# A change to a kernel

A Trainium2 kernel in Tile. Each change is traced through the code before it is run; then its result is given, and at the end why.

## The inputs

From the reference program:

~~~python
D_MODEL = 1024
BATCH = 1
SEQ = 256
DEPTH = 1
CHUNK = 64
CONV_DIM = D_MODEL
CONV_WIDTH = 31
GLA_HEADS = 4
GLA_DK = D_MODEL // 2
GLA_DV = D_MODEL
GLA_HK = GLA_DK // GLA_HEADS
GLA_HV = GLA_DV // GLA_HEADS
GATE_RANK = 16
GATE_TAU = 16.0
N_GROUPS = 8
EXPERTS_PER_GROUP = 8
N_EXPERTS = N_GROUPS * EXPERTS_PER_GROUP
TOP_K = 2
D_EXPERT = D_MODEL // 2
MOE_BLOCK = 128
LN_EPS = 1e-5
RMS_EPS = 1e-6
DEEPNORM_ALPHA = (2.0 * DEPTH) ** 0.25
DEEPNORM_BETA = (8.0 * DEPTH) ** -0.25
IN_SPLITS = (CONV_DIM, CONV_DIM, GLA_DK, GLA_DK, GLA_DV, GLA_DV, GATE_RANK, D_MODEL, D_MODEL)
D_IN_PROJ = sum(IN_SPLITS)
PLE_DIM = 256
EPS = 1e-6
LRU_WIDTH = 1024
LRU_BLOCKS = 8
LRU_BLOCK = LRU_WIDTH // LRU_BLOCKS
LRU_CONV = 4
LRU_C = 8.0
N_HEADS = 8
HEAD_DIM = 128
N_KV_HEADS = 2
GROUP = N_HEADS // N_KV_HEADS
ATTN_WIDTH = N_HEADS * HEAD_DIM
KV_WIDTH = N_KV_HEADS * HEAD_DIM
IDX_HEADS = 8
IDX_DIM = 64
TOPK_MAX = 256
Q_BLOCK = 128
N_BUCKETS = 32
MAX_DISTANCE = 128
D_FF = 3072
def setup_inputs(seed=0):
    out = dict(first_inputs(seed))
    for name, value in second_inputs(seed + 1).items():
        if name != "x":
            out[name + "_2"] = value
    return out
def setup_inputs(seed=0):
    import zlib
    import numpy as np
    out = dict(_drawn_inputs(seed))
    spreads = {}
    factors = {'b_in': 3.885,
     'conv_b': 3.681,
     'conv_ln_g': 2.86,
     'conv_ln_b': 5.34,
     'b_conv_out': 4.132,
     'b_gate_up': 3.554,
     'gla_norm_g': 3.708,
     'b_router_group': 6.873,
     'b_router_expert': 7.423,
     'lru_conv_b_2': 4.165,
     'lru_ba_2': 64.0,
     'lru_bx_2': 43.147,
     'q_norm_2': 8.0,
     'k_norm_2': 8.0,
     'ffn_conv_b_2': 8.0,
     'ple_norm_2': 7.568}
    for name, (base, spread) in spreads.items():
        noise = np.random.default_rng([zlib.crc32(name.encode()), seed]).standard_normal(out[name].shape)
        drawn = base * np.exp(spread * noise) if base else spread * noise
        out[name] = __import__('jax').numpy.asarray(drawn.astype(out[name].dtype))
    for name, factor in factors.items():
        out[name] = (out[name] * factor).astype(out[name].dtype)
    return out
~~~

## The kernel

This version passes the check below. Parts that the changes do not touch are left out, as marked.

~~~python
import math
from contextlib import ExitStack
import numpy as np
import concourse.bass as bass
import concourse.tile as tile
from concourse import mybir
F32 = mybir.dt.float32
F32R = mybir.dt.float32r
I32 = mybir.dt.int32
U32 = mybir.dt.uint32
AF = mybir.ActivationFunctionType
ALU = mybir.AluOpType
AX = mybir.AxisListType
PSUM = bass.MemoryType.PSUM
T = 256
D = 1024
P = 128
KC = D // P
NT = T // P
# ... lines 20 to 23 left out
N_EXP = 64
CAP = 32
# ... lines 26 to 39 left out
VEC = {}
ROW = {}
CON = {}
# ... lines 43 to 59 left out
NCON = _pack(CON, [("ident", 128), ("sl", 128), ("su", 128), ("cind", 2), ("iota", 64), ("causal", 128), ("buck", 384)])
# ... lines 61 to 65 left out
def consts():
# ... lines 67 to 71 left out
    put("ident", np.eye(P))
# ... lines 73 to 84 left out
def layout(inp):
# ... lines 86 to 109 left out
    wm = np.empty((N_EXP, 6, P, 2, 1024), np.float32)
    wm[:, 0:4, :, :, 0:512] = g["w1"][0].reshape(N_EXP, 4, 2, P, 512).transpose(0, 1, 3, 2, 4)
    wm[:, 0:4, :, :, 512:1024] = g["w3"][0].reshape(N_EXP, 4, 2, P, 512).transpose(0, 1, 3, 2, 4)
    wm[:, 4:6] = g["w2"][0].reshape(N_EXP, 4, P, 2, 512).transpose(0, 3, 2, 1, 4).reshape(N_EXP, 2, P, 2, 1024)
    out["wm"] = wm.reshape(N_EXP, 6, P, 2048)
# ... lines 115 to 142 left out
    row = {
        "b_k": b1("k"), "b_v": b1("v"), "b_out": g["b_out"][0],
        "ln1_g": g["ln1_g"][0], "ln1_b": g["ln1_b"][0],
        "ln2_g": g["ln2_g"][0], "ln2_b": g["ln2_b"][0],
        "mix_norm": g["mix_norm_2"][0], "ffn_norm": g["ffn_norm_2"][0], "ple_norm": g["ple_norm_2"][0],
        "b_rt": np.concatenate([g["b_router_group"][0], g["b_router_expert"][0]]),
# ... lines 149 to 152 left out
def nop():
    pass
class Builder:
    def __init__(self, tc, I, ctx, probe=None):
        self.tc, self.nc, self.I = tc, tc.nc, I
# ... lines 158 to 161 left out
        self.after, self.ready = None, []
        pool = lambda **k: ctx.enter_context(tc.tile_pool(**k))
        self.cpool = pool(name="cpool", bufs=1)
        self.ring = pool(name="ring", bufs=N_RING[0])
# ... lines 166 to 174 left out
    def nm(self, s):
        self.n += 1
        return f"{s}_{self.n}"
    def t(self, pool, shape, tag, dt=F32, bufs=None):
        kw = {} if bufs is None else {"bufs": bufs}
        return pool.tile(shape, dt, tag=tag, name=self.nm(tag), **kw)
    def ps(self):
        return self.t(self.psum, [P, 512], "ps")
    def v(self, name, i=0, n=1):
        o, _ = VEC[name]
        return self.vec[:, o + i:o + i + n]
    def c(self, name):
        o, n = CON[name]
        return self.con[:, o:o + n]
    def row(self, pool, name, tag=None, n=None, bufs=None):
        o, w = ROW[name]
        t = self.t(pool, [P, w], tag or name, bufs=bufs)
        self.nc.sync.dma_start(t, self.I["row"][0:1, o:o + w].to_broadcast([P, w]))
        return t
    def spread_row(self, t, name):
        nc = self.nc
        o, w = ROW[name]
        nc.scalar.dma_start(t[0:1, :], self.I["row"][0:1, o:o + w])
        def part(c):
            ps = self.ps()
            nc.tensor.matmul(ps, self.ones[0:1, :], t[0:1, c:c + 512], start=True, stop=True)
            nc.scalar.copy(t[:, c:c + 512], ps)
        return [lambda c=c: part(c) for c in range(0, w, 512)]
    def load_gain(self, name):
        o, w = ROW[name]
        self.nc.sync.dma_start(self.gain, self.I["row"][0:1, o:o + w].to_broadcast([P, w]))
    def load(self, src, pool=None):
        w = self.t(pool or self.ring, [P, 2048], "w")
        self.nc.sync.dma_start(w, src)
        return w
    def next_w(self):
# ... lines 211 to 213 left out
        return self.load(self.W[self.wi - 1])
    def pump(self, n=None):
        if n is None:
# ... lines 217 to 221 left out
        for _ in range(min(n, len(self.bg))):
            self.bg.pop(0)()
    def split(self, src, shape, pool, tag="hl"):
# ... lines 225 to 228 left out
        for i in range(n):
            ks = slice(i * shape[1] // n, (i + 1) * shape[1] // n)
            nc.scalar.copy(hi[:, ks], src[:, ks])
            with self.tc.issue_after(self.after.ins) if self.after is not None else ExitStack():
# ... lines 233 to 235 left out
    def split_psum(self, hi, lo, ps):
        self.nc.scalar.copy(hi, ps)
        return self.nc.vector.tensor_tensor(lo, ps, hi.bitcast(F32), ALU.subtract)
    def proj_T(self, n, xh, xl, evac, j0=0):
        nc = self.nc
        for j in range(j0, j0 + n):
# ... lines 242 to 244 left out
            for m in range(2):
                o = ps[:, m, :]
                ms = slice(m * P, (m + 1) * P)
# ... lines 248 to 255 left out
    def proj_tok(self, nk, xh, xl, evac):
        nc = self.nc
        pss = [self.ps() for _ in range(NT)]
        for kg in range(nk):
            w = self.next_w().rearrange("p (k c) -> p k c", k=4)
            hi, lo = self.split(w, [P, 4, 512], self.hl)
            for t in range(NT):
                ts = slice(t * P, (t + 1) * P)
# ... lines 264 to 281 left out
    def norm_gain(self, st, t, y, out, g):
# ... lines 283 to 287 left out
        for c in range(2):
            cs = slice(c * 512, (c + 1) * 512)
            r = nc.vector.scalar_tensor_tensor(out[:, cs], y[c], mv[:, 0:1], g[:, cs], ALU.subtract, ALU.mult)
        return rs, r
    def norm_end(self, out, rs, b):
        for c in range(2):
            cs = slice(c * 512, (c + 1) * 512)
            self.nc.vector.scalar_tensor_tensor(out[:, cs], out[:, cs], rs, b[:, cs], ALU.mult, ALU.add)
    def setup(self):
        nc, I = self.nc, self.I
# ... lines 298 to 300 left out
        self.xt = self.t(self.ring, [P, KC, T], "w")
        for h in range(2):
            hs = slice(4 * h, 4 * h + 4)
            nc.sync.dma_start(self.xt[:, hs, :], I["xT"].rearrange("p (k t) -> p k t", k=KC)[:, hs, :])
        w = self.t(self.ring, [P, 2048], "w")
        for h in range(2):
            nc.sync.dma_start(w[:, h * 1024:(h + 1) * 1024], I["w1"][0][:, h * 1024:(h + 1) * 1024])
# ... lines 308 to 310 left out
        nc.sync.dma_start(self.wsm, I["wsm"].rearrange("p (k c) -> p k c", k=KC))
        nc.sync.dma_start(self.vec, I["vec"])
        nc.sync.dma_start(self.con, I["con"])
        nc.sync.dma_start(self.rel, I["rel"])
        o, n = ROW["b_rt"]
        self.b_rt = self.t(cp, [P, n], "b_rt")
        nc.sync.dma_start(self.b_rt[0:1, :], I["row"][0:1, o:o + n])
    def block1(self):
        nc, I, tc = self.nc, self.I, self.tc
        self.W, self.wi = I["w1"], 0
        ident = self.c("ident")
        with ExitStack() as es:
# ... lines 323 to 326 left out
            s = self.s1 = self.moe_ctx.enter_context(tc.tile_pool(name="s1", bufs=5))
            self.g8 = self.moe_ctx.enter_context(tc.tile_pool(name="g8", bufs=4))
# ... lines 329 to 332 left out
            def q4(shape):
                if not rest:
                    w = self.t(self.g8, [P, 2, 1024], "w")
# ... lines 336 to 341 left out
            for h in range(2):
                hs = slice(4 * h, 4 * h + 4)
                nc.scalar.copy(xh[:, hs, :], xtv[:, hs, :])
                nc.vector.tensor_tensor(xl[:, hs, :], xtv[:, hs, :], xh[:, hs, :].bitcast(F32), ALU.subtract)
            gup = self.t(g4, [P, 513], "gup")
            nc.sync.dma_start(gup, I["gup"])
# ... lines 348 to 386 left out
            self.fg += [nop] * 5 + [dec0] + [nop] * 6 + [dec1, nop, dec2, nop, dec3, dec4]
            u = s8([P, 8, T])
            acc = self.t(self.pa, [P, 8, T], "w")
            cw = VEC["conv_w"][0]
            def tap(m, j):
                wj = self.vec[:, cw + m * CW + j:cw + m * CW + j + 1]
                d = CW - 1 - j
                a = acc[:, m, d:]
# ... lines 395 to 431 left out
            for c in range(2):
                cs = slice(c * 512, (c + 1) * 512)
# ... lines 434 to 436 left out
            def state(n):
                t, r = n // 2, (n % 2) * 64
                st = q4([P, 4, 256])
                for hp in range(2):
                    ps = self.ps()
                    for i in range(2):
                        h = 2 * hp + i
                        nc.tensor.matmul(ps[:, i * 256:(i + 1) * 256], kt[r:r + 64, t, h * P:(h + 1) * P],
                                         vt[r:r + 64, t, h * 256:(h + 1) * 256], start=True, stop=True, tile_position=(r, 0))
                    if n == 0:
                        nc.scalar.copy(st[:, 2 * hp:2 * hp + 2, :], ps.rearrange("p (i v) -> p i v", i=2))
                        continue
# ... lines 449 to 453 left out
            def outs(t):
                ssq = self.t(self.small, [P, 4], "ssq")
                for hp in range(2):
                    ps = self.ps()
                    pso[t, hp] = ps
                    for i in range(2):
                        h = 2 * hp + i
                        for b in range(2):
                            n = 2 * t + b
                            nc.tensor.matmul(ps[b * 64:(b + 1) * 64, i * 256:(i + 1) * 256], qt[:, h, n * 64:(n + 1) * 64],
                                             states[n][:, h, :], start=True, stop=True, tile_position=(0, b * 64))
# ... lines 465 to 469 left out
            def outT(t, hp):
# ... lines 471 to 475 left out
                for i in range(4):
                    nc.tensor.transpose(ps[:, i * P:(i + 1) * P], og[:, i * P:(i + 1) * P], ident)
                fs, ts = slice(4 * hp, 4 * hp + 4), slice(t * P, (t + 1) * P)
# ... lines 479 to 483 left out
            def gate(b0):
                sg = [q4([P, 4, T]) for _ in range(2)]
# ... lines 486 to 491 left out
            self.early = [self.load(I["wm"][0, 0], s), self.load(I["wm"][0, 1], self.pb)]
# ... lines 493 to 497 left out
            self.probe("conv", acc)
            zs = []
            self.conv_norm(acc, s8, q4, g4, zs)
# ... lines 501 to 506 left out
            self.early += [self.load(I["wm"][0, 2 + j], p) for j, p in enumerate((s, s, self.g8))]
            mh, ml = self.t(late, [P, 8, T], "m", F32R), self.t(late, [P, 8, T], "m", F32R)
            def ev_c(j, o):
                sv = sga[j // 2][:, 2 * (j % 2):2 * (j % 2) + 2, :]
                js = slice(2 * j, 2 * j + 2)
# ... lines 512 to 516 left out
                nc.scalar.copy(mh[:, js, :], sv)
                nc.vector.tensor_tensor(ml[:, js, :], sv, mh[:, js, :].bitcast(F32), ALU.subtract)
            self.proj_T(4, zh, zl, ev_c)
            self.early.append(self.load(I["wm"][0, 5], self.pa))
# ... lines 521 to 523 left out
            nc.sync.dma_start(x1, I["x"].rearrange("p (t d) -> p t d", t=NT))
            self.load_gain("b_out")
            ln = self.t(s, [P, 2 * D], "w")
            for i, n in enumerate(("ln1_g", "ln1_b")):
                o, w = ROW[n]
                nc.sync.dma_start(ln[:, i * D:(i + 1) * D], I["row"][0:1, o:o + w].to_broadcast([P, w]))
# ... lines 530 to 537 left out
            def rbias0():
# ... lines 539 to 542 left out
                nc.scalar.copy(self.b_rt[0:1, :], ps[0:1, :72])
            def rbias1():
                ps = self.ps()
                nc.tensor.matmul(ps[:, :72], self.ones[0:1, :], self.b_rt[0:1, :], start=True, stop=True)
                nc.scalar.copy(self.b_rt, ps[:, :72])
            self.fg += [rbias0, nop, rbias1]
# ... lines 549 to 552 left out
    def conv_norm(self, acc, s8, q4, g4, zs):
        nc = self.nc
        bc = lambda v: v.rearrange("p (o t) -> p o t", o=1).to_broadcast([P, 4, T])
        mean, diag = self.t(g4, [P, T], "mean"), self.t(g4, [P, NT, P], "diag")
        pv, rstd = [], []
        def n1():
            ps = self.ps()
            for m in range(8):
                nc.tensor.matmul(ps[:, :T], self.ones, acc[:, m, :], start=(m == 0), stop=(m == 7))
            nc.scalar.mul(mean, ps[:, :T], 1.0 / D)
            pv.extend([self.ps(), self.ps()])
        def n2(h):
            hs = slice(4 * h, 4 * h + 4)
            nc.vector.tensor_tensor(acc[:, hs, :], acc[:, hs, :], bc(mean), ALU.subtract)
            sq = q4([P, 4, T])
            nc.scalar.activation(sq, acc[:, hs, :], AF.Square)
# ... lines 569 to 572 left out
        def n3():
            for t in range(NT):
                rs = self.t(self.small, [P, 1], "crs")
                self.rpow(rs, pv[t][:, 0:1], 1.0 / D, LN_EPS)
                nc.vector.tensor_scalar(diag[:, t, :], self.c("ident"), rs, None, ALU.mult)
# ... lines 578 to 582 left out
        def n4(h):
            zh, zl = zs
            hs = slice(4 * h, 4 * h + 4)
            nc.vector.tensor_tensor(acc[:, hs, :], acc[:, hs, :], bc(rstd[0]), ALU.mult)
            for m in range(4 * h, 4 * h + 4):
                nc.scalar.activation(acc[:, m, :], acc[:, m, :], AF.Silu, bias=self.v("cln_b", m), scale=self.v("cln_g", m))
            nc.scalar.copy(zh[:, hs, :], acc[:, hs, :])
            nc.vector.tensor_tensor(zl[:, hs, :], acc[:, hs, :], zh[:, hs, :].bitcast(F32), ALU.subtract)
        self.fg += [n1, lambda: n2(0), lambda: n2(1), n3, n3b, lambda: n4(0), lambda: n4(1)]
    def route(self, q, al, pool):
        nc = self.nc
        ident = self.c("ident")
# ... lines 595 to 604 left out
        nc.scalar.mul(al[:, 0, :], ident, ALPHA)
# ... lines 606 to 608 left out
        for t in range(NT):
            r, last = self.norm_gain(st, t, [x1[:, t, c * 512:(c + 1) * 512] for c in range(2)], x1[:, t, :], g)
            rs.append(r)
            ts = slice(t * P, (t + 1) * P)
            for h in range(2):
                ps = self.ps()
                for i in range(4):
                    f = 4 * h + i
                    nc.tensor.transpose(ps[:, i * P:(i + 1) * P], x1[:, t, f * P:(f + 1) * P], ident)
                nc.scalar.copy(x1T[:, 4 * h:4 * h + 4, ts], ps.rearrange("p (i t) -> p i t", i=4))
# ... lines 619 to 622 left out
        with self.tc.issue_after(last.ins):
            for t in range(NT):
                nc.vector.scalar_tensor_tensor(lg[:, t, :], pl[t][:, :72], rs[t], self.b_rt, ALU.mult, ALU.add)
            for t in range(NT):
                self.norm_end(x1[:, t, :], rs[t], b)
        self.probe("x1", x1)
        self.acc = [[self.ps() for _ in range(2)] for _ in range(NT)]
        def acc0(t):
            for c in range(2):
                nc.tensor.matmul(self.acc[t][c], al[:, t, :], x1[:, t, c * 512:(c + 1) * 512], start=True, stop=True)
        acc0(0)
        B8 = [P, NT, 8]
        last = lambda a: a.rearrange("p (t o) -> p t o", o=1).to_broadcast(B8)
        io8 = self.c("iota")[:, 0:8].rearrange("p (o e) -> p o e", o=1).to_broadcast(B8)
        cand = sm(B8, "cand")
        im = sm([P, NT], "im")
        def first_max(src, tag):
            m, oh = sm([P, NT], tag + "m"), sm(B8, tag + "o")
            nc.vector.tensor_reduce(m, src, AX.X, ALU.max)
            nc.vector.tensor_tensor(cand, src, last(m), ALU.is_equal)
            nc.vector.scalar_tensor_tensor(cand, cand, -100.0, io8, ALU.mult, ALU.add)
            nc.vector.tensor_reduce(im, cand, AX.X, ALU.min)
            nc.vector.tensor_tensor(oh, cand, last(im), ALU.is_equal)
            return m, oh
        gl = lg[:, :, 0:8]
        gm, oh = first_max(gl, "g")
        tmp = sm([P, NT, 8, 8], "tmp")
        for t in range(NT):
            nc.vector.tensor_tensor(tmp[:, t], lg[:, t, 8:72].rearrange("p (g e) -> p e g", g=8),
                                    oh[:, t, :].rearrange("p (o g) -> p o g", o=1).to_broadcast([P, 8, 8]), ALU.mult)
        el = sm(B8, "el")
        r = nc.vector.tensor_reduce(el, tmp, AX.X, ALU.add)
        with self.tc.issue_after(r.ins):
            nc.vector.tensor_scalar(al[:, 1, :], ident, ALPHA, None, ALU.mult)
        acc0(1)
        v1, e1 = first_max(el, "a")
        nc.vector.scalar_tensor_tensor(el, e1, -3.0e38, el, ALU.mult, ALU.add)
        v2, e2 = first_max(el, "b")
        ee = sm(B8, "ee")
        nc.vector.tensor_tensor(ee, e1, e2, ALU.add)
        ind = sm([P, NT, 64], "ind")
        def spread(out, e, t):
            nc.vector.tensor_tensor(out.rearrange("p (g e) -> p g e", g=8),
                                    oh[:, t, :].rearrange("p (g o) -> p g o", o=1).to_broadcast([P, 8, 8]),
                                    e[:, t, :].rearrange("p (o e) -> p o e", o=1).to_broadcast([P, 8, 8]), ALU.mult)
        for t in range(NT):
            spread(ind[:, t, :], ee, t)
        rk = self.rk
        ps = self.ps()
        nc.tensor.matmul(ps[:, 0:64], self.c("su"), ind[:, 0, :], start=True, stop=True)
        nc.tensor.matmul(ps[:, 64:128], self.c("su"), ind[:, 1, :], start=True, stop=False)
        nc.tensor.matmul(ps[:, 64:128], self.ones, ind[:, 0, :], start=False, stop=True)
        nc.vector.scalar_tensor_tensor(rk, ps[:, 0:128].rearrange("p (t e) -> p t e", t=NT), 1.0, ind, ALU.add, ALU.mult)
        nc.vector.tensor_scalar(rk, rk, -1.0, None, ALU.add)
        d, se, w1 = sm([P, NT], "d"), sm([P, NT], "se"), sm([P, NT], "w1")
        ex = sm(B8, "ex")
        nc.vector.tensor_tensor(ex, gl, last(gm), ALU.subtract)
        nc.scalar.activation(ex, ex, AF.Exp)
        nc.vector.tensor_reduce(se, ex, AX.X, ALU.add)
        nc.vector.tensor_tensor(d, v2, v1, ALU.subtract)
        nc.scalar.activation(d, d, AF.Exp)
        nc.vector.scalar_tensor_tensor(w1, d, 1.0, se, ALU.add, ALU.mult)
        nc.vector.reciprocal(w1, w1)
        nc.vector.tensor_tensor(e2, e2, last(d), ALU.mult)
        nc.vector.tensor_tensor(e1, e1, e2, ALU.add)
        nc.vector.tensor_tensor(e1, e1, last(w1), ALU.mult)
        for t in range(NT):
            spread(self.wt[:, t, :], e1, t)
        ps = self.ps()
        nc.tensor.matmul(ps[:, :64], self.ones, ind[:, 0, :], start=True, stop=False)
        nc.tensor.matmul(ps[:, :64], self.ones, ind[:, 1, :], start=False, stop=True)
        cnt = sm([P, 64], "cnt")
        nc.vector.tensor_copy(cnt, ps[:, :64])
        self.probe("rk", rk)
        self.probe("wt", self.wt)
        return cnt
    def gather(self, G, xg, ne):
        nc = self.nc
        n = ne * CAP
        for k in range(KC):
            ps = self.ps()
            for t in range(NT):
# ... lines 705 to 711 stand in the diff
            w = wts[k // 2][:, (k % 2) * 1024:(k % 2 + 1) * 1024]
            for j in range(4):
                nc.tensor.matmul(pa[j * 32:(j + 1) * 32, :256], xg[:, k, c0:c0 + CAP], w[:, j * 256:(j + 1) * 256],
                                 start=(k == 0), stop=(k == KC - 1), tile_position=(0, j * 32), skip_group_check=True)
        h = self.t(q, [64, 256], "h")
        nc.scalar.activation(h, pa[0:64, :256], AF.Silu)
        nc.vector.tensor_tensor(h, h, pa[64:128, :256], ALU.mult)
        pt = self.ps()
        for i in range(2):
            nc.tensor.transpose(pt[:, i * 64:(i + 1) * 64], h[:, i * P:(i + 1) * P], self.c("ident")[0:64, 0:64])
# ... lines 722 to 743 stand in the diff
        nc, tc = self.nc, self.tc
        wm = self.I["wm"]
        with ExitStack() as es:
            es.enter_context(self.moe_ctx)
            pool = lambda **k: es.enter_context(tc.tile_pool(side="right", **k))
            q = pool(name="mq", bufs=2)
            s = pool(name="ms", bufs=1)
            self.rk = self.t(s, [P, NT, 64], "rk", bufs=1)
            self.wt = self.t(s, [P, NT, 64], "wt", bufs=1)
            r3 = es.enter_context(ExitStack())
            ring3 = r3.enter_context(tc.tile_pool(name="ring3", bufs=N_RING[2], side="right"))
            cnt = self.route(self.t(s, [P, D], "ys"), self.t(s, [P, NT, 4 * CAP], "W"), ring3)
            rk, wt = self.rk, self.wt
            iota = self.c("iota")
            turn = [self.s1, self.pb, self.s1, self.s1, self.g8, self.pa] + [self.ring2] * N_RING[1] + [self.g8] * 3 \
                + [self.s1] * 2 + [self.ring] * N_RING[0] + [ring3] * N_RING[2]
            self.nl = 6
            def load(src):
                if self.early:
                    return self.early.pop(0)
                pool = turn[self.nl % len(turn)]
                self.nl += 1
                return load(src) if pool is self.pb and self.rb is not None else self.load(src, pool)
            self.rb = None
            for g in range(16):
                gs = slice(g * 4, (g + 1) * 4)
                G = self.t(s, [P, NT, 4 * CAP], "G")
                W = self.t(s, [P, NT, 4 * CAP], "W")
                for t in range(NT):
                    Gv = G[:, t].rearrange("p (e c) -> p e c", c=CAP)
                    nc.vector.tensor_tensor(
                        Gv, iota[:, 0:CAP].rearrange("p (o c) -> p o c", o=1).to_broadcast([P, 4, CAP]),
                        rk[:, t, gs].rearrange("p (e o) -> p e o", o=1).to_broadcast([P, 4, CAP]), ALU.is_equal)
                    nc.vector.tensor_tensor(
                        W[:, t].rearrange("p (e c) -> p e c", c=CAP), Gv,
                        wt[:, t, gs].rearrange("p (e o) -> p e o", o=1).to_broadcast([P, 4, CAP]), ALU.mult)
                xg = self.t(s, [P, KC, 4 * CAP], "xg")
                self.gather(G, xg, 4)
                ps = self.ps()
                for t in range(NT):
                    nc.tensor.transpose(ps[:, t * P:(t + 1) * P], W[:, t, :], self.c("ident"))
                WT = self.t(s, [P, T], "WT")
                nc.scalar.copy(WT, ps[:, :T])
                ys = self.t(s, [P, D], "ys")
# ... lines 788 to 795 stand in the diff
                        rows = self.spread_row(lg, "ln2_g") + self.spread_row(lb, "ln2_b")
# ... lines 797 to 803 stand in the diff
                        self.rb = self.t(self.pb, [P, 8, T], "w")
                    j = N_BIAS * (e - E_BIAS)
                    if 0 <= j < T:
                        self.early_bias(j, min(N_BIAS, T - j), self.rel)
                self.combine(WT, ys)
            st = self.t(self.small, [P, NT, 2, 6], "bst", bufs=1)
            for t in range(NT):
                for c in range(2):
                    self.ln_stats(st, t, c, self.acc[t][c])
            ss = self.t(self.small, [P, NT, 2], "rss")
            for t in range(NT):
                self.norm_end(self.x1[:, t, :], self.norm_gain(st, t, self.acc[t], self.x1[:, t, :], lg)[0], lb)
                for c in range(2):
                    self.sq_half(ss, t, c)
            self.probe("x2", self.x1)
            r3.close()
            return ss
    def moe_rest_tables(self, cnt, s):
        nc = self.nc
        f = lambda tag: self.t(s, [P, 64], tag, bufs=1)
        st, en = f("nbs"), f("nbe")
        w = self.t(s, [P, NT, 4 * CAP], "W")
        nb, tmp = w[:, 0, 0:64], w[:, 1, 0:64]
        nc.vector.tensor_scalar(nb, cnt, float(CAP), None, ALU.is_gt)
        for m in range(2, T // CAP):
            nc.vector.tensor_scalar(tmp, cnt, float(CAP * m), None, ALU.is_gt)
            nc.vector.tensor_tensor(nb, nb, tmp, ALU.add)
        nc.vector.tensor_tensor_scan(en, self.ones[:, 0:64], nb, 0.0, ALU.mult, ALU.add)
        nc.vector.tensor_tensor(st, en, nb, ALU.subtract)
        tot = self.t(s, [P, 1], "ntot", I32, bufs=1)
        nc.vector.tensor_copy(tot, en[:, 63:64])
        jc = self.t(s, [P, 1], "jc", bufs=1)
        nc.vector.memset(jc, 0.0)
        return st, en, tot, jc
    def moe_rest(self, tabs, rk, wt, s, q):
        nc, tc = self.nc, self.tc
        st, en, tot, jc = tabs
        iota = self.c("iota")
        total = nc.values_load(tot[0:1, 0:1], min_val=0, max_val=N_BLK)
        with tc.If(total > 0):
            with tc.For_i(0, total, 1):
                S = self.t(s, [P, 64], "rS", bufs=1)
                a = self.t(s, [P, 64], "ra", bufs=1)
                nc.vector.tensor_scalar(S, st, jc, None, ALU.is_le)
                nc.vector.tensor_scalar(a, en, jc, None, ALU.is_gt)
                nc.vector.tensor_tensor(S, S, a, ALU.mult)
                ef = self.t(s, [P, 2], "ref", bufs=1)
                ei = self.t(s, [P, 1], "rei", I32, bufs=1)
                nc.vector.tensor_tensor(a, S, iota, ALU.mult)
                nc.vector.tensor_reduce(ef[:, 0:1], a, AX.X, ALU.add)
                nc.vector.tensor_copy(ei, ef[:, 0:1])
                nc.vector.tensor_scalar(a, st, jc, -1.0, ALU.subtract, ALU.mult)
                nc.vector.scalar_tensor_tensor(a, a, 1.0, S, ALU.add, ALU.mult)
                nc.vector.tensor_reduce(ef[:, 1:2], a, AX.X, ALU.add)
                nc.vector.tensor_scalar(ef[:, 1:2], ef[:, 1:2], float(CAP), None, ALU.mult)
                G = self.t(s, [P, NT, CAP], "rG", bufs=1)
                Wr = self.t(s, [P, NT, CAP], "rW", bufs=1)
                rw = self.t(s, [P, NT, 2], "rrw", bufs=1)
                for t in range(NT):
                    for i, src in enumerate((rk, wt)):
                        nc.vector.tensor_tensor(a, S, src[:, t, :], ALU.mult)
                        nc.vector.tensor_reduce(rw[:, t, i:i + 1], a, AX.X, ALU.add)
                    nc.vector.tensor_tensor(rw[:, t, 0:1], rw[:, t, 0:1], ef[:, 1:2], ALU.subtract)
                    nc.vector.tensor_scalar(G[:, t, :], iota[:, 0:CAP], rw[:, t, 0:1], None, ALU.is_equal)
# ... lines 868 to 874 stand in the diff
                xg = tail[:, D + T:D + 2 * T].rearrange("p (k c) -> p k c", k=KC)
                self.gather(G, xg, 1)
                ps = self.ps()
                for t in range(NT):
                    nc.tensor.transpose(ps[0:CAP, t * P:(t + 1) * P], Wr[:, t, :], self.c("ident"))
                nc.vector.tensor_copy(WT[0:CAP, :], ps[0:CAP, :T])
                self.expert(wts, xg, 0, ys, 0, q)
                self.combine(WT, ys, CAP)
    def early_bias(self, j0, n, rel):
        nc = self.nc
        o, _ = CON["buck"]
        ps = self.ps()
        for i in range(n):
            j = j0 + i
            x = 127 - j if j < 128 else 127 + 128 - (j - 128)
            nc.tensor.matmul(ps[:, i * 8:(i + 1) * 8], self.con[0:32, o + x:o + x + P], rel, start=True, stop=True)
        nc.vector.tensor_copy(self.rb[:, :, j0:j0 + n], ps[:, :n * 8].rearrange("p (j h) -> p h j", h=8))
    def sq_half(self, ss, t, c):
        j = self.ps()
        self.nc.scalar.activation(j, self.x1[:, t, c * 512:(c + 1) * 512], AF.Square, scale=D ** -0.5, accum_out=ss[:, t, c:c + 1])
    def rms_T(self, ss, s8, q):
        nc = self.nc
        hi, lo = s8([P, KC, T], F32R), s8([P, KC, T], F32R)
        rs = self.t(self.small, [P, NT], "rrs")
        for t in range(NT):
            m = self.t(self.small, [P, 1], "rms")
            nc.vector.tensor_scalar(m, ss[:, t, 0:1], ss[:, t, 1:2], RMS_EPS, ALU.add, ALU.add)
            nc.gpsimd.tensor_tensor(rs[:, t:t + 1], m, self.mhalf[:, :1], ALU.pow)
        for t in range(NT):
            xs = self.t(q, [P, D], "q", bufs=self.nq)
            for b in range(2):
                bs = slice(b * 512, (b + 1) * 512)
                nc.vector.scalar_tensor_tensor(xs[:, bs], self.x1[:, t, bs], rs[:, t:t + 1], self.gain[:, bs], ALU.mult, ALU.mult)
                ps = self.ps()
                for i in range(4):
                    f = 4 * b + i
                    nc.tensor.transpose(ps[:, i * P:(i + 1) * P], xs[:, f * P:(f + 1) * P], self.c("ident"))
                r = self.split_psum(hi[:, 4 * b:4 * b + 4, t * P:(t + 1) * P], lo[:, 4 * b:4 * b + 4, t * P:(t + 1) * P],
                                ps.rearrange("p (i t) -> p i t", i=4))
        return hi, lo, r
    def softplus_neg(self, out, lam):
        nc = self.nc
        f = lambda tag: self.t(self.small, [P, 8], tag)
        a, e, y, y2, z = f("sp1"), f("sp2"), f("sp3"), f("sp4"), f("sp5")
        nc.scalar.activation(a, lam, AF.Abs)
        nc.scalar.activation(e, a, AF.Exp, scale=-1.0)
        nc.vector.tensor_scalar(y, e, 2.0, None, ALU.add)
        nc.vector.reciprocal(y, y)
        nc.vector.tensor_tensor(y, y, e, ALU.mult)
        nc.vector.tensor_tensor(y2, y, y, ALU.mult)
        nc.vector.memset(z, 1.0 / 19.0)
        for k in (17, 15, 13, 11, 9, 7, 5, 3, 1):
            nc.vector.tensor_tensor(z, z, y2, ALU.mult)
            nc.vector.tensor_scalar(z, z, 1.0 / k, None, ALU.add)
        nc.vector.scalar_tensor_tensor(z, z, 2.0, y, ALU.mult, ALU.mult)
        nc.vector.tensor_scalar(a, lam, -1.0, 0.0, ALU.mult, ALU.max)
        nc.vector.tensor_tensor(out, z, a, ALU.add)
    def ple(self, c):
        nc = self.nc
        w = self.t(self.ring, [P, 2048], "w")
        nc.sync.dma_start(w[:, 0:1536], self.I["wpp"][c])
        pss = []
        for t in range(NT):
            pss.append(self.ps())
            for k in range(2):
                nc.tensor.matmul(pss[t], w[:, D + k * T + t * P:D + k * T + (t + 1) * P], w[:, k * 512:(k + 1) * 512],
                                 start=(k == 0), stop=(k == 1))
        return pss
    def block2(self, out, ss):
        nc, I, tc = self.nc, self.I, self.tc
        self.W, self.wi = I["w2"], 0
        x = self.x1
        ident = self.c("ident")
        def q4(shape, dt=F32):
            return self.t(qp, shape, "q", dt)
        with ExitStack() as es:
            self.hl = es.enter_context(tc.tile_pool(name="hl2", bufs=3))
            s = es.enter_context(tc.tile_pool(name="s2", bufs=6))
            inner = es.enter_context(ExitStack())
            qp = inner.enter_context(tc.tile_pool(name="q2", bufs=7))
# ... lines 955 to 962 left out
            wab = self.load(I["wab"]).rearrange("p (n d) -> p n d", n=16)
            xh, xl, self.after = self.rms_T(ss, s8, qp)
            self.load_gain("ffn_norm")
            at = inner.enter_context(tc.tile_pool(name="at", bufs=1))
            bg = self.bg.append
            self.npump = 1
            yh, yl = s8([P, 8, T], F32R), s8([P, 8, T], F32R)
# ... lines 970 to 1019 left out
            self.proj_tok(2, xh, xl, lambda t, o: nc.scalar.copy(kv[:, t, :], o))
# ... lines 1021 to 1034 left out
            def ktrans():
                psk = self.ps()
                for t in range(NT):
                    for h in range(2):
                        nc.tensor.transpose(psk[:, h * T + t * P:h * T + (t + 1) * P], kv[:, t, h * P:(h + 1) * P], ident)
# ... lines 1040 to 1042 left out
            pss = [self.ps() for _ in range(NT)]
            def ev_q(j, o):
# ... lines 1045 to 1051 left out
                self.fg += [nop, sums]
# ... lines 1053 to 1060 left out
            self.proj_T(2, xh, xl, lambda j, o: nc.scalar.copy(qiT[:, 2 * j:2 * j + 2, :], o))
            wsm2 = self.t(self.ring, [P, KC, 72], "w")
            nc.sync.dma_start(wsm2, I["wsm2"].rearrange("p (k c) -> p k c", k=KC))
# ... lines 1064 to 1071 left out
            nc.scalar.copy(wiT[64:72, :], ps[64:72, :T])
            for r in (0, 64):
                nc.scalar.copy(kiT[r:r + 64, :], ps[0:64, :T])
            wis = self.t(at, [P, NT, 8], "wis")
            def wiswap():
                ps = self.ps()
                for t in range(NT):
                    nc.tensor.transpose(ps[:, t * 8:(t + 1) * 8], wiT[64:72, t * P:(t + 1) * P], ident[64:72, 64:72])
# ... lines 1080 to 1084 left out
            def score(t, h):
                n, sc = (t + 1) * P, neg[t]
                ps = self.ps()
                r0 = (h % 2) * 64
                nc.tensor.matmul(ps[:, :n], qiT[r0:r0 + 64, h // 2, t * P:(t + 1) * P], kiT[r0:r0 + 64, :n], start=True, stop=True,
                                 tile_position=(r0, 0))
# ... lines 1091 to 1111 left out
            for f in (ktrans, nop, nop, wiswap):
# ... lines 1113 to 1134 left out
            def probT(t, h):
                L = Ls.pop((t, h))
                pt = self.ps()
                for b in range(t + 1):
                    nc.tensor.transpose(pt[:, b * P:(b + 1) * P], L[:, b * P:(b + 1) * P], ident)
                if t == 0:
                    nc.scalar.copy(PT0[:, h, :], pt[:, :P])
                else:
                    nc.scalar.copy(PT1[:, :, h, :], pt[:, :2 * P].rearrange("p (b t) -> p b t", b=2))
# ... lines 1144 to 1158 left out
            def ev_l(j, o):
                i = slice(2 * (j % 2), 2 * (j % 2) + 2)
                js = slice(2 * j, 2 * j + 2)
# ... lines 1162 to 1164 left out
                nc.scalar.copy(yh[:, js, :], gl)
                nc.vector.tensor_tensor(yl[:, js, :], gl, yh[:, js, :].bitcast(F32), ALU.subtract)
# ... lines 1167 to 1169 left out
            for g in range(2):
# ... lines 1171 to 1173 left out
                self.proj_T(2, yh, yl, lambda j, o: nc.vector.scalar_tensor_tensor(
                    m1[:, 2 * j:2 * j + 2, :], sg[:, 2 * (j % 2):2 * (j % 2) + 2, :], 1.0, o, ALU.add, ALU.mult), 2 * g)
            self.probe("m1a", m1)
            sgb = [q4([P, 4, T]) for _ in range(2)]
# ... lines 1178 to 1181 left out
            for h in range(2):
                hs = slice(4 * h, 4 * h + 4)
# ... lines 1184 to 1193 left out
            def ev_b(j, o):
                m = slice(2 * j, 2 * j + 2)
# ... lines 1196 to 1198 left out
                nc.scalar.copy(mh[:, m, :], m1[:, m, :])
# ... lines 1200 to 1215 left out
            def ple_norm(c):
                pss = self.ple(c)
                r = self.rms_T(ss, s8, qp)
                for t in range(NT):
                    nc.scalar.copy(pp[:, t, c * 512:(c + 1) * 512], pss[t])
# ... lines 1221 to 1225 left out
            for i in range(12):
# ... lines 1227 to 1243 left out
                def ev_fu(j, o):
                    js = slice(2 * (j % 4), 2 * (j % 4) + 2)
                    nc.vector.tensor_tensor(gt, gt, o, ALU.mult)
                    h, l = hh[j // 4][:, js, :], hl[j // 4][:, js, :]
                    nc.scalar.copy(h, gt)
# ... lines 1249 to 1261 left out
            for c in range(2):
                cs = slice(c * 512, (c + 1) * 512)
# ... lines 1264 to 1270 left out
def kernel(**inputs):
# ... lines 1272 to 1275 left out
    arrays, I = {}, {}
    for name, a in lay.items():
        arrays[f"in_{name}_dram"] = a
        I[name] = nc.dram_tensor(f"in_{name}_dram", a.shape, mybir.dt.from_np(a.dtype), kind="ExternalInput").ap()
    out = nc.dram_tensor("out_0_dram", (1, T, D), F32, kind="ExternalOutput").ap()
    with tile.TileContext(nc) as tc, ExitStack() as ctx:
        b = Builder(tc, I, ctx)
# ... lines 1283 to 1288 left out
~~~

## The check

Each version is built for the chip and then run in the instruction-level simulator with its race detector on. The run must end, and the outputs must be finite and agree with the reference within bounds. A version can fail by a data race, a semaphore race, a deadlock, NaN or inf, wrong values, a read of memory that it has not written, or a refusal by the build. The simulator fills memory that was never written with NaN and refuses most reads of bytes that still belong to an earlier tile. Tile gives a tile its slot at its first write; tiles of one tag take their slots in the order in which the code first writes them, while other ready work may be reordered; a deadlock over slots is found when the kernel is built.

## Change 1, to the kernel above

~~~diff
--- before.py
+++ after.py
@@ -705,7 +705,7 @@
                 nc.tensor.matmul(ps[:, :n], self.x1[:, t, k * P:(k + 1) * P], G[:, t, :n], start=(t == 0), stop=(t == NT - 1))
             eng = nc.scalar.copy if k % 2 else nc.vector.tensor_copy
             eng(xg[:, k, :n], ps[:, :n])
-    def expert(self, wts, xg, c0, ys, r0, q, last=False):
+    def expert(self, wts, xg, c0, ys, r0, q, mid=nop):
         nc = self.nc
         pa = self.ps()
         for k in range(KC):
@@ -722,22 +722,20 @@
         hT = self.t(q, [P, 2, 2, CAP], "hT")
         nc.vector.tensor_copy(hT, pt[:, 0:128].rearrange("p (i a c) -> p i a c", i=2, a=2))
         for c in range(2):
-            py = self.ps()
+            py = [self.ps() for _ in range(2)]
             for k in range(4):
                 w = wts[4 + c][:, k * 512:(k + 1) * 512]
                 for j in range(4):
-                    nc.tensor.matmul(py[j * 32:(j + 1) * 32, :P], hT[:, k % 2, k // 2, :], w[:, j * P:(j + 1) * P],
+                    nc.tensor.matmul(py[j % 2][j * 32:(j + 1) * 32, :P], hT[:, k % 2, k // 2, :], w[:, j * P:(j + 1) * P],
                                      start=(k == 0), stop=(k == 3), tile_position=(0, j * 32), skip_group_check=True)
-            if last:
-                eng = nc.scalar.copy if c else nc.vector.tensor_copy
-                eng(ys[:, c * P:(c + 1) * P], py[:, :P])
-                continue
             for j in range(4):
                 eng = nc.scalar.copy if j % 2 else nc.vector.tensor_copy
-                eng(ys[r0:r0 + CAP, c * 512 + j * P:c * 512 + (j + 1) * P], py[j * 32:(j + 1) * 32, :P])
+                eng(ys[r0:r0 + CAP, c * 512 + j * P:c * 512 + (j + 1) * P], py[j % 2][j * 32:(j + 1) * 32, :P])
+            if c == 0:
+                mid()
     def combine(self, WT, ys, rows=P):
-        for t in range(NT):
-            for c in range(2):
+        for c in range(2):
+            for t in range(NT):
                 self.nc.tensor.matmul(self.acc[t][c], WT[:rows, t * P:(t + 1) * P], ys[:rows, c * 512:(c + 1) * 512],
                                       start=False, stop=True, skip_group_check=True)
     def moe(self):
@@ -788,8 +786,6 @@
                 for i in range(4):
                     e = 4 * g + i
                     wts = [load(wm[e, j]) for j in range(6)]
-                    if e == N_EXP - 1:
-                        self.moe_rest(tabs, rk, wt, s, q)
                     if e == 60:
                         lgb = self.t(ring3, [P, 2048], "w")
                         lg, lb = lgb[:, 0:D], lgb[:, D:]
@@ -797,7 +793,8 @@
                     if e == 62:
                         for f in rows:
                             f()
-                    self.expert(wts, xg, i * CAP, ys, i * CAP, q)
+                    last = e == N_EXP - 1
+                    self.expert(wts, xg, i * CAP, ys, i * CAP, q, (lambda: self.moe_rest(tabs, rk, wt, s, q)) if last else nop)
                     if e == 1:
                         tabs = self.moe_rest_tables(cnt, s)
                     if e == E_BIAS:
@@ -868,7 +865,7 @@
                     nc.vector.tensor_scalar(Wr[:, t, :], G[:, t, :], rw[:, t, 1:2], None, ALU.mult)
                 nc.vector.tensor_scalar(jc, jc, 1.0, None, ALU.add)
                 e = nc.sync.value_load(ei[0:1, 0:1], min_val=0, max_val=N_EXP - 1)
-                wts = [self.load(self.I["wm"][bass.ds(e, 1), j].rearrange("o p c -> (o p) c"), self.s1 if j < 2 else self.g8)
+                wts = [self.load(self.I["wm"][bass.ds(e, 1), j].rearrange("o p c -> (o p) c"), self.s1 if j < 2 else self.ring)
                        for j in range(6)]
                 tail = self.t(self.pa, [P, 2048], "w")
                 ys, WT = tail[:, 0:D], tail[:, D:D + T]
~~~

### Trace

1. The diff, in order.
   - `expert` loses `last=False` and gains `mid=nop`.
   - `py` becomes two "ps" banks; matmul j and its copy use `py[j % 2]` at partitions 32j to 32j+31.
   - The `if last:` block goes.
   - `mid()` runs after the c=0 copies.
   - `combine` swaps its t and c loops.
   - `moe` drops the `moe_rest` call made before expert 63 and passes it as `mid` for e=63.
   - In `moe_rest`, weights j=2..5 move from `self.g8` to `self.ring`.

2. Facts on names. `nop` is a module function defined above `Builder`, so the default resolves. The printed callers are `self.expert(wts, xg, i * CAP, ys, i * CAP, q, ...)` and `self.expert(wts, xg, 0, ys, 0, q)`; neither used `last=`. The lambda reads `tabs`, bound at e=1 and needed at e=63. It is called inside that same trip. The inner expert has `mid=nop`, so there is no recursion. The new local `last` in `moe` has no other printed reader there; the `last` of `route` is another scope.

3. PSUM writes, c=0. For k=0, j=0 writes bank A partitions 0-31, j=1 bank B 32-63, j=2 bank A 64-95, j=3 bank B 96-127. Each has `start=(k == 0)`. Could j=2's start clear j=0's partial sum? By the Trainium skill's PSUM page a start clears the bits of the bank times the quadrants written, and these quadrants differ. At k=1 every j finds its own bits set and adds; k=3 ends the sum. Each output starts at 32j and the tile position is (0, 32j), so they match. All are one row tile with K=128, so the different-row-tile collision does not arise.

4. PSUM reads. j=0 and 2 go to VectorE from bank A; j=1 and 3 go to ScalarE from bank B. The two readers never share a bank within a pair. Every read takes exactly the 32 partitions and 128 columns that were written, so the unwritten quadrants of A and B are never read. The copies write fp32 SBUF at `ys[r0:r0+32]`, columns c*512+j*128: r0=0 at i=0, 96 at i=3. All four column blocks are covered.

5. Does the pair exhaust PSUM? `self.acc` keeps four [P,512] fp32 banks of the eight, if the pool has eight (its line is left out). Expert needs `pa`, then `pt`, then a pair, all with later readers traced immediately. `pa` is finished by the `h` multiply and `pt` by the `hT` copy. Both c=0 banks are finished by copies traced before `mid()`. So no bank other than `acc` is pinned across the nested work, and two simultaneous banks fit in four.

6. Nested tiles at e=63. Outer `hT` is read again in c=1 after the nested code. `q` has `bufs=2`; the inner expert takes one `hT` for its loop body, in the slot expert 62 has finished with. Outer `h` has been consumed by the transposes. Outer hT occupies one slot and inner hT the other, so neither is waiting on c=1. In `s`, the nested tags are rS, ra, ref, rei, rG, rW, rrw, all distinct from G, W, xg, WT and ys. Inner xg, ys and WT are views of `tail`, so outer `ys`, half written, is not overwritten.

7. Weight slots: which outer weights outlive `mid()`? c=0 reads `wts[4]`; c=1 reads only `wts[5]`. `wts[0..3]` were read by `pa`. Before the change all six were live over the `moe_rest` call, which needed two s1 slots of five, four g8 slots of four, and `self.pa`. As that version builds, none of expert 63's six sits in g8, since g8 has exactly four slots. If `pa` has one slot, which its left-out line would show, none sits there either. So `tail` keeps its slot.

8. Could the ring now deadlock? Four tiles are written to tag "w" of `ring` inside the body, and all four live together: the inner expert reads j=2,3 in `pa` and j=4,5 in c. `ring` has `N_RING[0]` slots, a constant left out. If the outer `wts[5]` is in ring, five are needed; otherwise four. The turn list is 11+N_RING[0]+N_RING[1]+N_RING[2] long, and pb entries are skipped once `rb` is set from E_BIAS, also left out, so the position of `wts[5]` cannot be formed. The risk is a real one: a ring of three, or of four with `wts[5]` in it, would wait on a c=1 matmul traced after the loop. The printed lines do not show either condition.

9. Other ring holders: `xt` and the first weights of block1 were long consumed. `lgb` is in ring3, not ring. For s1, two slots are requested, and at most `wts[5]` of expert 63 remains beside any long-lived tile, fewer than before. No added pin appears there.

10. Does the loop reuse ring tiles safely over trips? Trip 0 loads six weights by DMA and the inner expert reads them; the default back edge is a full barrier, so trip 1's loads follow those reads. Tile also places the waits against expert 60-63 readers of the old slots. The DMAs are HWDGE on sync, destination [128,2048] fp32, the shape `w` has. The DMA page needs a completion wait for dependent accesses, and Tile creates those from the tile history.

11. Values and order. Nested `combine(WT, ys, CAP)` accumulates with `start=False` into `acc`, whose first start is in `acc0`. No other start touches those banks. Outer `combine(WT, ys)` follows with all of `ys` written. Swapping t and c visits the same four pairs (0,0),(1,0),(0,1),(1,1), each once; distinct banks, so sums are unchanged. `gather` in the nested loop reads `self.x1` before `norm_end` rewrites it after all groups. `rk`, `wt`, `st`, `en` and `jc` still hold their values. If total is 0 the If body is skipped and c=1 goes on.

12. Removed code: the `if last` block was reached by no printed call and carried no explicit wait. Moving the `moe_rest` call drops none either, as semaphores come from traced accesses.

13. Weighing. PSUM quadrants, banks, names, `hT` and the accumulator sums close on printed lines. The riskiest new access is the four ring loads while outer `wts[5]` is held; what closes most of it is that c=1 reads only `wts[4 + c]`, leaving one pinned weight, with the ring depth unseen. The forecast is a pass, with a slot deadlock at build as the main alternative.

Verdict before the run: it passes the check (chance of passing: 77 in 100).

### Result

The version passed the check.

## Why change 1 passed

A near version failed with a data race:

~~~text
PsumBankConflict: PSUM bank conflict (core 0): PE WRITE(ps_279_2805) and the earlier PE WRITE(ps_279_2805) both use PSUM bank 2, partitions 0-31, and nothing orders them: the earlier instruction is PE instruction #6647 and engine PE is only synchronized with PE instructions through #6646. PSUM collision: two Tensor Engine matmuls from different row tiles (stationary operands at SBUF partitions 0 and 32, tiling mode 32x128) write the same PSUM bank quadrant (partitions 0-127 and 0-127) without ordering. The PE array runs different row tiles of one tiling mode concurrently; on trn2 this is NRT error 1004 (PSUM_COLLISION) at 4 or more fp32 columns per matmul and silently wrong sums at 1-2 colum [cut]
~~~

From that version to this one (the hunks that bear on the fault; one other is left out):

~~~diff
--- before.py
+++ after.py
@@ -723,22 +723,18 @@
         nc.vector.tensor_copy(hT, pt[:, 0:128].rearrange("p (i a c) -> p i a c", i=2, a=2))
         for c in range(2):
-            py = self.ps()
+            py = [self.ps() for _ in range(2)]
             for k in range(4):
                 w = wts[4 + c][:, k * 512:(k + 1) * 512]
                 for j in range(4):
-                    nc.tensor.matmul(py[j * 32:(j + 1) * 32, :P], hT[:, k % 2, k // 2, :], w[:, j * P:(j + 1) * P],
+                    nc.tensor.matmul(py[j % 2][j * 32:(j + 1) * 32, :P], hT[:, k % 2, k // 2, :], w[:, j * P:(j + 1) * P],
                                      start=(k == 0), stop=(k == 3), tile_position=(0, j * 32), skip_group_check=True)
-            if last is not None:
-                eng = nc.scalar.copy if c else nc.vector.tensor_copy
-                eng(ys[:, c * P:(c + 1) * P], py[:, :P])
-                if c == 0:
-                    last()
-                continue
             for j in range(4):
                 eng = nc.scalar.copy if j % 2 else nc.vector.tensor_copy
-                eng(ys[r0:r0 + CAP, c * 512 + j * P:c * 512 + (j + 1) * P], py[j * 32:(j + 1) * 32, :P])
+                eng(ys[r0:r0 + CAP, c * 512 + j * P:c * 512 + (j + 1) * P], py[j % 2][j * 32:(j + 1) * 32, :P])
+            if c == 0:
+                mid()
     def combine(self, WT, ys, rows=P):
-        for t in range(NT):
-            for c in range(2):
+        for c in range(2):
+            for t in range(NT):
                 self.nc.tensor.matmul(self.acc[t][c], WT[:rows, t * P:(t + 1) * P], ys[:rows, c * 512:(c + 1) * 512],
                                       start=False, stop=True, skip_group_check=True)
@@ -787,14 +783,4 @@
                 WT = self.t(s, [P, T], "WT")
                 nc.scalar.copy(WT, ps[:, :T])
-                if g == 15:
-                    for t in range(NT):
-                        nc.vector.tensor_tensor(
-                            W[:, t].rearrange("p (j c) -> p j c", j=4), G[:, t, 3 * CAP:].rearrange("p (o c) -> p o c", o=1).to_broadcast([P, 4, CAP]),
-                            wt[:, t, N_EXP - 1:].rearrange("p (e o) -> p e o", o=1).to_broadcast([P, 4, CAP]), ALU.mult)
-                    ps = self.ps()
-                    for t in range(NT):
-                        nc.tensor.transpose(ps[:, t * P:(t + 1) * P], W[:, t, :], self.c("ident"))
-                    WL = self.t(s, [P, T], "W")
-                    nc.scalar.copy(WL, ps[:, :T])
                 ys = self.t(s, [P, D], "ys")
                 for i in range(4):
@@ -808,16 +794,6 @@
                         for f in rows:
                             f()
-                    if e == N_EXP - 1:
-                        self.combine(WT, ys, 3 * CAP)
-                        yl = self.t(s, [P, T], "G")
-                        self.expert(wts, xg, i * CAP, yl, 0, q, lambda: self.moe_rest(tabs, rk, wt, s, q))
-                        for c in range(2):
-                            for t in range(NT):
-                                for j in range(4):
-                                    js = slice(j * CAP, (j + 1) * CAP)
-                                    nc.tensor.matmul(self.acc[t][c][:, j * P:(j + 1) * P], WL[js, t * P:(t + 1) * P], yl[js, c * P:(c + 1) * P],
-                                                     start=False, stop=True, tile_position=(j * CAP, 0), skip_group_check=True)
-                        break
-                    self.expert(wts, xg, i * CAP, ys, i * CAP, q)
+                    last = e == N_EXP - 1
+                    self.expert(wts, xg, i * CAP, ys, i * CAP, q, (lambda: self.moe_rest(tabs, rk, wt, s, q)) if last else nop)
                     if e == 1:
                         tabs = self.moe_rest_tables(cnt, s)
@@ -827,6 +803,5 @@
                     if 0 <= j < T:
                         self.early_bias(j, min(N_BIAS, T - j), self.rel)
-                if g < 15:
-                    self.combine(WT, ys)
+                self.combine(WT, ys)
             st = self.t(self.small, [P, NT, 2, 6], "bst", bufs=1)
             for t in range(NT):
~~~

Four banks, `self.acc`, collect every expert's output through accumulating TensorE matmuls, and they could most easily have broken at the last expert. The near version kept expert 63 in a narrow `yl`, one 32-row block per column block. It added the blocks with `WL[js, ...]`, `yl[js, ...]` and `tile_position=(j * CAP, 0)`. For one t and c, j=0 and j=1 use stationary rows starting at 0 and 32. Both write all 128 output partitions of the same bank, at different columns. The message names exactly row tiles 0 and 32, mode 32x128, in bank 2; the pair is likely j=0 and j=1. The deciding rule is in the message and in the Trainium skill's PSUM page: different row tiles of one tiling mode must not write one bank and quadrant unordered.

Here expert 63 writes `ys[r0:r0 + CAP, ...]` with r0=96, and `self.combine(WT, ys)` contracts all 128 rows in one matmul per bank. The nested `self.combine(WT, ys, CAP)` has 32 rows but always starts at row 0, so no second row tile exists. Swapping t and c only reorders four distinct banks.

In `expert` all four j use K=128 and differ only in column tile, which may share a bank. `mid()` comes after the c=0 copies and leaves only outer `hT` and `wts[5]` to be read by c=1.

On a chip. No chip run of this version is shown, and a pass in the simulator leaves that open.

The trace in hindsight. The forecast was right. Steps 3 and 11 decided it, but step 11 counted starts and pairs and never checked the row tile of the `combine` matmuls, the risk the near run shows.

Step 8, false: "all four live together" and a ring of three "would wait on a c=1 matmul". The inner `pa` loop reads only `wts[0..3]`, so the slots of j=2 and 3 free before j=4 and 5 are needed. With no outer `wts[5]` pinned, three slots make no cycle. Step 13 names the other case of step 8, the four ring loads while outer `wts[5]` is held.

Steps 5, 7 and 8 leaned on left-out pool sizes; the pass settles that no slot deadlock arises.

To carry over. When a change alters how the last expert's output joins a PSUM accumulation, list each matmul's stationary start partition and K beside its bank, since row tiles 0 and 32 of one tiling mode writing one bank and quadrant unordered collide even at disjoint columns.
